# A change to a kernel

A Trainium2 kernel in raw Bass. Each change is traced through the code before it is run; then its result is given, and at the end why.

## The inputs

From the reference program:

~~~python
D_MODEL = 1024
BATCH = 1
SEQ = 1024
DEPTH = 2
N_EVEN = (DEPTH + 1) // 2
N_ODD = DEPTH // 2
MLA_HEADS = 8
MLA_NOPE = 64
MLA_ROPE = 32
MLA_V = 64
MLA_Q_RANK = 256
MLA_KV_RANK = 128
MLA_COLS = MLA_Q_RANK + MLA_KV_RANK + MLA_ROPE
MLA_SCALE = (MLA_NOPE + MLA_ROPE) ** -0.5
Q_BLOCK = 128
GDN_HEADS = 8
GDN_DK = 64
GDN_DV = 64
GDN_CONV = 4
GDN_CHUNK = 64
GDN_QKV = GDN_HEADS * (2 * GDN_DK + GDN_DV)
GDN_COLS = GDN_QKV + 2 * GDN_HEADS + GDN_HEADS * GDN_DV
HY_IN = MLA_COLS + GDN_COLS
HY_MIX = MLA_HEADS * MLA_V + GDN_HEADS * GDN_DV
RET_HEADS = 8
RET_DK = D_MODEL // RET_HEADS
RET_DV = 2 * D_MODEL // RET_HEADS
RET_CHUNK = 128
RET_IN = RET_HEADS * (2 * RET_DK + 2 * RET_DV)
RET_MIX = RET_HEADS * RET_DV
N_GROUPS = 4
EXPERTS_PER_GROUP = 8
N_EXPERTS = N_GROUPS * EXPERTS_PER_GROUP
TOP_K_IN_GROUP = 2
EXPERT_FF = 512
MOE_BLOCK = 128
ROPE_BASE = 10000.0
LN_EPS = 1e-5
RMS_EPS = 1e-6
DEEPNORM_ALPHA = (2.0 * DEPTH) ** 0.25
N_MOD = 6
~~~

The reference program's inputs, by name, type and shape:

~~~text
x: float32 [1, 1024, 1024]
c: float32 [1, 1024]
positions: int32 [1, 1024]
ada_w: float32 [2, 1024, 6144]
ada_b: float32 [2, 6144]
ln_mix_g: float32 [2, 1024]
ln_mix_b: float32 [2, 1024]
ln_ffn_g: float32 [2, 1024]
ln_ffn_b: float32 [2, 1024]
hy_w_in: float32 [1, 1024, 2480]
mla_q_norm: float32 [1, 256]
mla_w_uq: float32 [1, 256, 768]
mla_kv_norm: float32 [1, 128]
mla_w_ukv: float32 [1, 128, 1024]
gdn_conv_w: float32 [1, 4, 1536]
gdn_a_log: float32 [1, 8]
gdn_dt_bias: float32 [1, 8]
gdn_norm: float32 [1, 64]
hy_w_out: float32 [1, 1024, 1024]
ret_w_in: float32 [1, 1024, 6144]
ret_gn_g: float32 [1, 2048]
ret_gn_b: float32 [1, 2048]
ret_w_out: float32 [1, 2048, 1024]
moe_w_group: float32 [2, 1024, 4]
moe_b_group: float32 [2, 4]
moe_w_expert: float32 [2, 1024, 32]
moe_b_expert: float32 [2, 32]
moe_w_gate: float32 [2, 32, 1024, 512]
moe_w_up: float32 [2, 32, 1024, 512]
moe_w_down: float32 [2, 32, 512, 1024]
~~~

## The kernel

This version passes the check below. Parts that the changes do not touch are left out, as marked.

~~~python
import math
from contextlib import ExitStack
import numpy as np
import concourse.bass as bass
from concourse import mybir
from concourse.alu_op_type import AluOpType as ALU
P = 128
D = 1024
T = 1024
NT = T // P
KD = D // P
DEPTH = 2
NMOD = 6
# ... lines 14 to 17 left out
HEADS = 8
# ... lines 19 to 22 left out
GD = 64
CONV = 4
QKV = HEADS * 3 * GD
CT = QKV // P
HY_IN = MLA_COLS + QKV + 2 * HEADS + HEADS * GD
RDK, RDV = 128, 256
RET_MIX = HEADS * RDV
NG, EPG = 4, 8
NE = NG * EPG
# ... lines 32 to 37 stand in the diff
STEADY = NE - 1
NBLK = SPARE + PAIRS // CAP + NE
NBLK = -(-NBLK // UNIT) * UNIT
NFREQ = RDK // 2
NVEC = DEPTH * NMOD
FIRST = 2
F32 = mybir.dt.float32
BF16 = mybir.dt.bfloat16
I32 = mybir.dt.int32
# ... lines 47 to 49 left out
class Chain:
    def __init__(self, eng, sem, base=0):
        self.eng, self.sem, self.base, self.n = eng, sem, base, 0
    def mark(self, ins):
        ins.then_inc(self.sem, 1)
# ... lines 55 to 58 left out
class Program:
    def __init__(self, nc, io):
        self.nc, self.io = nc, io
        self.keep = ExitStack()
        self.stages, self.left, self.cleared = 0, [], []
    def sb(self, ctx, name, shape, dt=F32):
        return ctx.enter_context(self.nc.sbuf_tensor(name, shape, dt))
    def ps(self, ctx, name, shape, dt=F32):
        return ctx.enter_context(self.nc.psum_tensor(name, shape, dt))
# ... lines 68 to 76 left out
    def keep_warm(self, pe, bank, n):
        for _ in range(n):
            pe.matmul(bank, self.ident[:, :], self.cos[:, :, :].rearrange("p t f -> p (t f)"), start=True, stop=True,
                      skip_group_check=True)
    def clear_left(self):
        nums = [h.num for h in self.left]
        if nums:
            self.nc.clear_and_free_semaphores(list(self.left))
            self.cleared.append((self.stages, [self.nc.alloc_semaphore(f"cleared_{n}", num=n) for n in nums]))
# ... lines 86 to 91 left out
        return ctx.enter_context(self.nc.Block(no_gpsimd_drain=True))
def ada_panel(io, v, kk):
    layer, m = v // NMOD, v % NMOD
    return io["ada_w"][layer, kk * P:(kk + 1) * P, m * D:(m + 1) * D]
def constants(g, x, hw):
    nc, io = g.nc, g.io
    k = g.keep
    g.ident = g.sb(k, "ident", [P, P])
    g.ones = g.sb(k, "ones", [P, P])
    g.upto = g.sb(k, "upto", [P, P])
    g.before = g.sb(k, "before", [P, P])
# ... lines 103 to 115 left out
    g.quarter = g.sb(k, "quarter", [P, 1])
    NV = DEPTH * NMOD * KD
    with ExitStack() as ctx:
# ... lines 119 to 129 left out
        turn = g.sb(ctx, "turn", [P, NT, NFREQ])
        turn_i = g.sb(ctx, "turn_i", [P, NT, NFREQ], I32)
        wada = g.sb(ctx, "wada", [P, FIRST, KD, D])
        part = g.sb(ctx, "part", [P, D])
# ... lines 134 to 267 left out
class Turn:
    def __init__(self, g, ctx, tag, layer, which, norm=None):
# ... lines 270 to 272 left out
        self.shift, self.scale = g.mod[:, layer, 3 * which, :], g.mod[:, layer, 3 * which + 1, :]
# ... lines 274 to 278 left out
    def fold(self, dve):
        shift, scale = self.plain
        gain, bias = (self.g.ln[:, n, :] for n in self.norm)
# ... lines 282 to 286 left out
        for half, out in enumerate((self.act_out, self.dve_out)):
# ... lines 288 to 293 left out
    def scalar(self, act, t, out):
# ... lines 295 to 297 left out
        for kk in range(4):
            ins = act.activation(out[:, kk, :], self.pt[0][:, kk * P:(kk + 1) * P], ACT.Identity,
                                 bias=self.shift[:, kk:kk + 1], scale=self.scale[:, kk:kk + 1])
        ins.then_inc(self.act_out, 1)
    def vector(self, dve, t, out):
        dve.wait_ge(self.turned, 2 * t + 2)
        for kk in range(4, 8):
            ins = dve.tensor_scalar(out[:, kk, :], self.pt[1][:, (kk - 4) * P:(kk - 3) * P],
# ... lines 306 to 325 left out
def bc(ap, shape):
    return ap.to_broadcast(list(shape))
class GatedDelta:
    def __init__(self, g, ctx):
        sb = lambda name, shape: g.sb(ctx, "gd_" + name, shape)
# ... lines 331 to 345 left out
def gdn_convolve(g, o, d, cw):
    nc, io = g.nc, g.io
    H = HEADS
    NQK = 2 * H * GD // P
    with ExitStack() as ctx:
# ... lines 351 to 465 left out
        def _(dve):
# ... lines 467 to 486 left out
            def conv(m):
# ... lines 488 to 494 left out
                for back in range(1, CONV):
                    ins = dve.scalar_tensor_tensor(out=a[:, back:], in0=x[:, 0:T - back],
# ... lines 497 to 579 left out
class HybridWeights:
    def __init__(self, g, ctx):
        self.NA = MLA_COLS + 2 * HEADS
        right = lambda name, n: ctx.enter_context(g.nc.sbuf_tensor("hi_" + name, [P, KD, n], F32, side="right"))
# ... lines 584 to 593 left out
    nc, io = g.nc, g.io
# ... lines 595 to 798 left out
    nc, io = g.nc, g.io
    NB = T // P
# ... lines 801 to 868 left out
            def turn(n):
                i = ITEMS[n][1]
                pe.wait_ge(normed, n + 1)
                for b in range(halves[n]):
                    h = halves_before[n] + b
                    if h >= 2:
                        pe.wait_ge(pTok, h - 1)
                    for j in range(4 * b, min(4 * b + 4, i + 1)):
                        mm = pe.transpose(pt[h % 2][:, (j - 4 * b) * P:(j - 4 * b + 1) * P],
                                          p[n % 2][:, j * P:(j + 1) * P], g.ident[:, :])
                    mm.then_inc(turned, 1)
# ... lines 880 to 985 left out
def delta_rule(g, o, d):
    nc = g.nc
    H, C, B = HEADS, P, 16
    W = H * GD
    with ExitStack() as ctx:
        sb = lambda name, shape, dt=F32: g.sb(ctx, "dr_" + name, shape, dt)
# ... lines 992 to 995 left out
        LT, AT = ring("LT", 3, [P, H, C]), ring("AT", 3, [P, H, C])
        kdec, v = ring("kdec", 4, [P, H, GD]), ring("v", 3, [P, H, GD])
        U, X, XT = ring("U", 2, [64, B, B]), ring("X", 2, [64, B, B]), ring("XT", 2, [64, B, B])
# ... lines 999 to 1008 left out
        bank = [g.ps(ctx, f"dr_b{i}", [P, 512]) for i in range(8)]
# ... lines 1010 to 1012 left out
        S = dict(zip(names, g.sems(ctx, "dr", *names)))
# ... lines 1014 to 1489 left out
        self.NX, self.NZ, self.turn, self.normed = NX, NZ, turn, normed
        self.g, self.x_dram, self.out_dram = g, x_dram, out_dram
        self.gain_row, self.bias_row = gain, bias
        self.gate = g.mod[:, layer, gate, :]
        sb = lambda name, shape: g.sb(ctx, f"{tag}_{name}", shape)
# ... lines 1495 to 1507 left out
        self.S = dict(zip(names, g.sems(ctx, tag, *names)))
        self.x_in = g.sems(ctx, tag, *[f"x_in{i}" for i in range(self.NX)])
# ... lines 1510 to 1539 left out
        for kk in range(KD):
# ... lines 1541 to 1544 left out
        for half in range(2):
# ... lines 1546 to 1565 left out
        S, z = self.S, self.z[t % self.NZ]
# ... lines 1567 to 1591 left out
        S, r = self.S, self.rstd[:, t:t + 1]
# ... lines 1593 to 1598 left out
        S, x = self.S, self.x[t % self.NX][:, :]
# ... lines 1600 to 1606 left out
        S, z = self.S, self.z[t % self.NZ]
# ... lines 1608 to 1612 left out
        dve.tensor_tensor(z[:, :], z[:, :], self.bias_b[:, :], ALU.add).then_inc(S["done"], 1)
    def scalar(self, act):
        S = self.S
# ... lines 1616 to 1627 left out
class Router:
    N = NG + NE
    def __init__(self, g, ctx, tag, layer):
        self.g, self.io, self.layer = g, g.io, layer
        right = lambda name, shape: ctx.enter_context(g.nc.sbuf_tensor(f"{tag}_{name}", shape, F32, side="right"))
        self.w, self.bias = right("w", [P, KD, self.N]), right("bias", [P, self.N])
        self.L = right("L", [P, NT, self.N])
        self.w_in, self.b_in, self.sums, self.copied_first, self.copied, self.back, self.done = g.sems(
            ctx, tag, "w_in", "b_in", "sums", "copied_first", "copied", "back", "done")
    def loads(self, sp):
        io, layer = self.io, self.layer
# ... lines 1639 to 1645 left out
    BATCHES = ((0, 2), (4, 1), (6, 1))
    COLUMNS = (0, 512, 256)
    def place(self, t):
        for n, (first, count) in enumerate(self.BATCHES):
# ... lines 1650 to 1653 left out
        first, count = self.BATCHES[n]
# ... lines 1655 to 1658 left out
        for kk in range(KD):
# ... lines 1660 to 1665 left out
    def copy_half(self, eng, copy, n, h, rows, bank):
        first, count = self.BATCHES[n]
        row, col = self.place(first + h * count)
        part, cols = slice(row, row + self.N), slice(col, col + count * P)
        eng.wait_ge(self.sums, n + 1)
        copy(rows[part, cols], bank[part, cols]).then_inc(self.copied if n else self.copied_first, 1)
    def turn_batch(self, pe, n, bank, rows):
        first, count = self.BATCHES[n]
# ... lines 1674 to 1676 left out
        for t in range(first, first + 2 * count):
            row, col = self.place(t)
            part = slice(row, row + self.N)
# ... lines 1680 to 1683 left out
    def add_bias(self, dve, n, bank):
        first, count = self.BATCHES[n]
# ... lines 1686 to 1692 left out
def mix_out(g, tag, mixT, nk, w, x_dram, out_dram, layer, router, mix_dram=None, normed=None):
    nc, io = g.nc, g.io
# ... lines 1695 to 1699 left out
        turn = Turn(g, ctx, f"{tag}t", layer, 1, norm=(layer, 2 + layer))
# ... lines 1701 to 1703 left out
        py = [g.ps(ctx, f"{tag}_py{i}", [P, D]) for i in range(3)]
# ... lines 1705 to 1792 left out
        for width in (RDK, RDK, RDV, RDV):
# ... lines 1794 to 1798 left out
        for off, width, cols in self.parts:
# ... lines 1800 to 1803 left out
def retention(g, mix_dram, rw):
    nc, io = g.nc, g.io
# ... lines 1806 to 1814 left out
    with ExitStack() as ctx:
        sb = lambda name, shape, dt=F32: g.sb(ctx, f"ret_{name}", shape, dt)
# ... lines 1817 to 1820 left out
        bias = sb("bias", [P, HEADS, RDV])
# ... lines 1822 to 1840 left out
        pa, pb, pc, pd = (g.ps(ctx, f"ret_p{n}", [P, 512]) for n in "abcd")
# ... lines 1842 to 1847 left out
        S = dict(zip(names, g.sems(ctx, "ret", *names)))
        stored = g.sems(ctx, "ret", *[f"stored{i}" for i in range(4)])
        block = g.stage(ctx)
        before = lambda s: max(s, 0)
        after = lambda s: s + 1
        def left(p, upper):
            return g.hT[:, KH:KD, (2 * p + upper) * P:(2 * p + upper + 1) * P]
        def first(p, upper):
# ... lines 1856 to 1969 left out
            def turn(s):
                pe.wait_ge(S["roped"], 6 * s + 6)
                pe.wait_ge(S["turnc"], before(s))
                for i in range(2):
                    mm = pe.transpose(p_turn[:, i * P:(i + 1) * P], qkr[s % 4][:, i, :], g.ident[:, :])
                mm.then_inc(S["turned"], 1)
# ... lines 1976 to 2035 left out
        def _(act):
# ... lines 2037 to 2043 left out
            def take(s):
                h = s // NT
                if s % 2 == 0:
                    act.wait_ge(S["one_two"], s // 2 + 1)
                    src = pa
                    act.wait_ge(S["out"], before(s - 3))
                    act.copy(proj[s % 4][:, V0:HW], pa[:, V0:HW])
                else:
                    act.wait_ge(S["c21"], s // 2 + 1)
                    src = proj[s % 4]
                act.wait_ge(S["roped"], max(6 * (s - 1), 0))
                for i in range(2):
                    ins = act.activation(qk[s % 2][:, i, :], src[:, i * RDK:(i + 1) * RDK], ACT.Copy,
                                         scale=decay[:, i, h:h + 1])
                ins.then_inc(S["taken"], 1)
# ... lines 2059 to 2096 left out
        def _(dve):
# ... lines 2098 to 2135 left out
            def free(s):
# ... lines 2137 to 2198 left out
                if chunk:
                    finish(e + 1)
                if new:
                    rope(2 * Q)
class Routing:
    def __init__(self, g, ctx, tag):
# ... lines 2205 to 2217 stand in the diff
    NH = 4
    with ExitStack() as ctx:
        sb = lambda name, shape, dt=F32: g.sb(ctx, f"{tag}_{name}", shape, dt)
        iota, tok = g.iota, g.tok
        slot = sb("slot", [P, 2, NT])
        pairf = sb("pairf", [P, NBLK])
        diag = sb("diag", [P, KD, P])
        gm, gs, gi, m1, m2, ex, tw = (sb(n, [P, NT]) for n in "gm gs gi m1 m2 ex tw".split())
        first = sb("first", [P, 2, NT])
# ... lines 2227 to 2230 left out
        C = sb("C", [P, NE, NT + 1])
# ... lines 2232 to 2237 left out
        rank = sb("rank", [P, NT, NE])
        st = sb("st", [P, 2, NT, NE])
        hi_i = sb("hi_i", [P, 2, NT], I32)
        lo, hi = sb("lo", [P, 2, NT]), sb("hi", [P, 2, NT])
        A = [sb(f"A{i}", [P, P]) for i in range(NH)]
        B = sb("B", [P, 2, NT, NBLK])
# ... lines 2244 to 2257 stand in the diff
        def _(sp):
            ew.first_loads(sp)
        @block.gpsimd
        def _(pool):
            pool.memset(zero[:, :], 0.0).then_inc(S["zeroed"], 1)
            pool.memset(C[:, :, 0], 0.0).then_inc(S["zeroed"], 1)
            pool.memset(later[:, :, :], 1.0).then_inc(S["zeroed"], 1)
            pool.wait_ge(S["zeroed"], 3)
            pool.memset(later[:, :, 0:1], 0.0).then_inc(S["zeroed"], 1)
            pool.memset(tokf[:, :], float(4 * PAIRS)).then_inc(S["zeroed"], 1)
            pool.memset(B[:, :, :, 0:SPARE], 0.0).then_inc(S["zeroed"], 1)
            pool.memset(bes[:, 0:SPARE], 0.0).then_inc(S["zeroed"], 1)
# ... lines 2270 to 2279 stand in the diff
            pe.wait_ge(S["onehot"], 1)
            pe.matmul(pr[:, 0:NT * NE], g.before[:, :], C[:, :, 1:NT + 1], start=True, stop=False)
            pe.matmul(pr[:, 0:NT * NE], g.ones[:, :], Cp[:, :, 0:NT], start=False, stop=True)
            pe.matmul(pr[:, NT * NE:(NT + 1) * NE], g.ones[:, :], Cp[:, :, NT], start=True, stop=True)\
                .then_inc(S["ranked"], 1)
            g.keep_warm(pe, pl[:, :], 6)
            for n in range(2 * NT):
# ... lines 2287 to 2292 stand in the diff
                               stop=True, skip_group_check=True)
            for c in range(4):
                mm = pe.matmul(pgate4[c * REST:(c + 1) * REST, 0:D // 4], g.ones[:, 0:REST], diag[:, 2 * c:2 * c + 2, :],
                               start=True, stop=True, skip_group_check=True)
            mm.then_inc(S["gated"], 1)
            pe.wait_ge(S["paired"], 1)
            for c in range(2):
                pe.matmul(pl[c * LOW:(c + 1) * LOW, 0:NBLK], g.ident[:, 0:LOW], pairf[:, :], start=True, stop=True,
                          skip_group_check=True)
            for c in range(4):
                mm = pe.matmul(pl[c * REST:(c + 1) * REST, NBLK:2 * NBLK], g.ident[:, LOW:CAP], pairf[:, :], start=True,
                               stop=True, skip_group_check=True)
            mm.then_inc(S["dealt"], 1)
        @block.scalar
        def _(act):
            act.wait_ge(S["grp"], 1)
            act.activation(t4[:, :, :], t4[:, :, :], ACT.Exp).then_inc(S["gexp"], 1)
# ... lines 2310 to 2316 stand in the diff
            act.wait_ge(S["gated"], 1)
            act.copy(r.gate[:, :], pgate[:, :]).then_inc(S["gatec"], 1)
            act.copy(r.gate4[:, :], pgate4[:, 0:D // 4]).then_inc(S["gatec"], 1)
        @block.vector
        def _(dve):
            ch = Chain(dve, S["steps"])
            tt = lambda out, a, b, op: ch.do(dve.tensor_tensor(out, a, b, op))
# ... lines 2324 to 2338 left out
            dve.tensor_tensor(t4[:, :, :], G, c3(gm[:, :], NG), ALU.subtract).then_inc(S["grp"], 1)
# ... lines 2340 to 2351 left out
            dve.wait_ge(S["zeroed"], 8)
            tt(C[:, :, 1:NT + 1].rearrange("p e t -> p t e"), O[:, 0, :, :], O[:, 1, :, :], ALU.add)
            ch.do(dve.tensor_tensor_scan(flat(Cp[:, :, :]), flat(later[:, :, :]), flat(C[:, :, :]), 0.0, ALU.mult, ALU.add))
            dve.sem_inc(S["onehot"], 1)
            dve.tensor_tensor(ex[:, :], m2[:, :], m1[:, :], ALU.subtract).then_inc(S["diff"], 1)
            dve.wait_ge(S["gexp"], 1)
            red(gs[:, :], t4[:, :, :], ALU.add)
            ch.do(dve.reciprocal(gs[:, :], gs[:, :]))
            dve.wait_ge(S["dexp"], 1)
# ... lines 2361 to 2364 left out
            dve.wait_ge(S["ranked"], 1)
# ... lines 2366 to 2380 left out
            dve.tensor_tensor(B[:, :, :, SPARE:NBLK].rearrange("p k t n -> p (k t) n"),
                              bc(iota[:, 0:NBLK - SPARE].unsqueeze(1), [P, 2 * NT, NBLK - SPARE]),
                              bc(flat(hi[:, :, :]).unsqueeze(2), [P, 2 * NT, NBLK - SPARE]), ALU.is_equal).then_inc(S["hit"], 1)
            for n in range(2 * NT):
                t, k = n // 2, n % 2
                if n >= NH:
                    dve.wait_ge(S["placed"], n - NH + 1)
                dve.tensor_scalar(A[n % NH][:, :], iota[:, :], lo[:, k, t:t + 1], tok[:, k, t:t + 1], ALU.is_equal,
                                  ALU.mult).then_inc(S["hit"], 1)
            tt(be[:, :, :], bc(iota[0:1, 0:NX].unsqueeze(2), [1, NX, NE]), bc(cum[0:1, :].unsqueeze(1), [1, NX, NE]),
               ALU.is_ge)
            dve.wait_ge(S["placed"], 2 * NT)
            ts(pairf[:, :], pk[:, 0:NBLK], 0.5, float(4 * PAIRS), ALU.is_lt, ALU.mult)
            dve.scalar_tensor_tensor(out=pairf[:, :], in0=pk[:, 0:NBLK], scalar=-1.0, in1=pairf[:, :],
# ... lines 2395 to 2403 stand in the diff
            ch.do(dve.tensor_copy(r.expert[:, :], bes[:, :]))
            for i in range(2):
                ts(usf[:, i:i + 1], cum[0:1, NE - 1:NE], float((NE + SPARE, (SPARE + STEADY) // UNIT)[i]), None, ALU.add)
            ch.do(dve.tensor_copy(r.used[:, :], usf[:, :]))
            dve.wait_ge(S["dealt"], 1)
            ts(r.dest[:, 0, :], pl[:, 0:NBLK], 2.0, g.low_half[:, 0:1], ALU.mult, ALU.add)
            ts(r.dest[:, 1, :], pl[:, NBLK:2 * NBLK], 4.0, g.quarter[:, 0:1], ALU.mult, ALU.add)
class ExpertWeights:
    def __init__(self, g, ctx, tag, layer):
        io = g.io
        self.gu = [g.sb(ctx, f"{tag}_gu{u}", [P, 2, KD, FF]) for u in range(UNIT)]
        self.d = [g.sb(ctx, f"{tag}_d{u}", [P, FF // P, D]) for u in range(UNIT)]
        self.gu_in = g.sems(ctx, tag, *[f"gu_in{u}" for u in range(UNIT)])
# ... lines 2417 to 2431 stand in the diff
            if n == 0:
                self.load_d(sp, (n + SPARE) % UNIT, n)
    def second_loads(self, sp):
        for n in range(1, UNIT):
            if n > 1:
                self.load_gu(sp, (n + SPARE) % UNIT, n)
            self.load_d(sp, (n + SPARE) % UNIT, n)
def experts(g, tag, r, ew, x_dram, y_dram, layer):
    nc, io = g.nc, g.io
    KF = FF // P
    FH, DH = FF // 2, D // 2
    FQ, DQ = FF // 4, D // 4
# ... lines 2444 to 2464 stand in the diff
        block = g.stage(ctx)
        FIRST_UNITS = 2
        STARTING = [(m, u) for m in range(FIRST_UNITS) for u in range(UNIT) if m * UNIT + u >= SPARE]
        LAST_UNIT = (SPARE + STEADY) // UNIT - 1
        END = (LAST_UNIT, UNIT - 1)
# ... lines 2470 to 2474 left out
        def reach(eng, sem, value):
            if not isinstance(value, int) or value > 0:
                eng.wait_ge(sem, value)
        def nth(m, u):
            return m * UNIT + u - (SPARE - 1)
        def held(m, u):
            return m + 1 if u >= SPARE else m
        def tail_nth(p):
            return p - (SPARE - 1)
        def tail_held(p):
            return p - (TAIL - LAST_UNIT - 1)
        def following(m, u):
            return (m, u + 1) if u < UNIT - 1 else (m + 1, 0)
        def preceding(m, u):
            return (m, u - 1) if u else (m - 1, UNIT - 1)
# ... lines 2490 to 2492 left out
        def _(sp):
            def gate_up_weights(m, u, e):
                sp.wait_ge(S["gu_a"], nth(m, u) - UNIT)
                sp.wait_ge(S["gu_b"], nth(m, u) - UNIT)
                ew.load_gu(sp, u, e)
            def down_weights(m, u, e):
# ... lines 2499 to 2505 stand in the diff
                down_weights(m, u, nth(m, u) - 1)
            with sp.Fori(FIRST_UNITS, LAST_UNIT + 1) as m:
                now = [sp.value_load(expert[0:1, bass.ds(m, 1), u], min_val=0, max_val=NE - 1) for u in range(UNIT)]
                for u in range(UNIT + 1):
                    if u < UNIT:
# ... lines 2511 to 2513 left out
            with sp.Fori(TAIL, places_end(sp)) as p:
                e = sp.value_load(r.expert[0:1, bass.ds(p, 1)], min_val=0, max_val=NE - 1)
                sp.wait_ge(S["gu_free"], tail_held(p) - 1)
                ew.load_gu(sp, 0, e)
                sp.wait_ge(S["d_free"], tail_held(p) - 1)
# ... lines 2519 to 2541 stand in the diff
            quarters = y_dram.rearrange("r (c n) -> (r c) n", c=4)
            dest = r.dest[:, :, :].rearrange("p s (m u) -> p m u s", u=UNIT)
            def rows_out(u):
                pool.sem_inc(S["asked"], 1)
                for s, (rows, parts) in enumerate(((halves, 2), (quarters, 4))):
                    pool.indirect_dma_start(out=rows, out_offset=bass.IndirectOffsetOnAxis(ap=didx[u][:, s:s + 1], axis=0),
                                            in_=y[u][s][:, :], in_offset=None, bounds_check=parts * PAIRS - 1,
                                            oob_is_err=False).then_inc(slots["stored"][u], 16)
            def scatter(m, u):
                pool.wait_ge(S["ya"], nth(m, u))
                pool.wait_ge(S["yb"], nth(m, u))
                pool.tensor_copy(didx[u][:, :], dest[:, bass.ds(m, 1), u, :].rearrange("p a s -> p (a s)"))\
                    .then_inc(slots["didxd"][u], 1)
                pool.wait_ge(slots["didxd"][u], held(m, u))
                rows_out(u)
            def tail_scatter(p):
                pool.wait_ge(S["ya"], tail_nth(p))
                pool.wait_ge(S["yb"], tail_nth(p))
                pool.tensor_copy(didx[0][:, :], r.dest[:, :, bass.ds(p, 1)].rearrange("p s a -> p (s a)"))\
# ... lines 2561 to 2566 stand in the diff
                        gather(m, u)
                        scatter(m - 1, u)
            with pool.Fori(3, LAST_UNIT + 1) as m:
                for u in range(UNIT):
                    gather(m, u)
                    scatter(m - 1, u)
            gather(LAST_UNIT + 1, 0)
            for u in range(UNIT):
                scatter(LAST_UNIT, u)
            with pool.Fori(TAIL, places_end(pool)) as p:
                tail_gather(p + 1)
# ... lines 2578 to 2640 stand in the diff
                with pe.If(second > 0):
                    down_rest(u).then_inc(S["down_b"], 1)
                with pe.Else():
                    pe.sem_inc(S["down_b"], 1)
            def is_full(m, u):
                return pe.value_load(full[0:1, bass.ds(m, 1), u], min_val=0, max_val=1)
# ... lines 2647 to 2653 stand in the diff
            def rest_gates(u, second):
                with pe.If(second > 0):
                    gate_up_rest(u).then_inc(S["gu_b"], 1)
                with pe.Else():
                    pe.sem_inc(S["gu_b"], 1)
            def block_of(m, u, prior=None, first=False):
                mb, ub = preceding(m, u)
                low_gates(u, held(m, u), nth(m, u))
                if prior is None and not first:
                    prior = is_full(mb, ub)
# ... lines 2664 to 2676 stand in the diff
                prior = block_of(m, u, prior, (m, u) == STARTING[0])
            with pe.Fori(FIRST_UNITS, LAST_UNIT + 1) as m:
# ... lines 2679 to 2717 stand in the diff
                for u in range(UNIT):
# ... lines 2719 to 2749 stand in the diff
                    dve.wait_ge(S[down], n)
                    if s and u == 0:
                        dve.sem_inc(S["d_free"], 1)
# ... lines 2753 to 2780 stand in the diff
    NR, NB = 4, 3
    with ExitStack() as ctx:
        sb = lambda name, shape: g.sb(ctx, f"{tag}_{name}", shape)
        if not ahead:
            gain_b, bias_b = sb("gain_b", [P, D]), sb("bias_b", [P, D])
# ... lines 2786 to 2792 left out
        py = [g.ps(ctx, f"{tag}_py{i}", [P, D]) for i in range(NB)]
        turn = Turn(g, ctx, f"{tag}t", layer + 1, 0, norm=(4, 5)) if ahead else None
        names = "vec_in weighed summed added stat moments rooted rstdd nmrd normed done".split()
        S = dict(zip(names, g.sems(ctx, tag, *names)))
# ... lines 2797 to 2802 left out
        def _(sp):
            for t in range(NT):
# ... lines 2805 to 2811 left out
                sp.dma_start(x[t % NR][:, :], x_dram[t * P:(t + 1) * P, :]).then_inc(r_in[t % NR], 16)
                if t == 1 and not ahead:
                    sp.dma_start(gain_b[:, :], io["ln_ffn_g"][layer].partition_broadcast(P)).then_inc(S["vec_in"], 16)
                    sp.dma_start(bias_b[:, :], io["ln_ffn_b"][layer].partition_broadcast(P)).then_inc(S["vec_in"], 16)
# ... lines 2816 to 2894 left out
        def _(act):
            for n in range(NT + 1):
# ... lines 2897 to 2901 left out
                if turn and n < NT:
# ... lines 2903 to 2906 left out
                    act.activation(z[n % NR][:, :], py[n % NB][:, :], ACT.Identity, bias=nmr[:, n:n + 1],
                                   scale=rstd[:, n:n + 1]).then_inc(S["normed"], 1)
# ... lines 2909 to 2915 left out
def moe(g, tag, x_dram, out_dram, layer, logits, router, following=None):
    with ExitStack() as ctx:
        r = Routing(g, ctx, tag)
        with ExitStack() as ectx:
            ew = ExpertWeights(g, ectx, f"{tag}w", layer)
# ... lines 2921 to 2928 left out
def build(nc, io, out):
# ... lines 2930 to 2932 left out
    g.y_dram = nc.dram_tensor("expert_rows", [PAIRS, D], F32).ap()
# ... lines 2934 to 2943 left out
        g.x_in, = g.sems(xctx, "m0", "x_all")
# ... lines 2945 to 2989 left out
    arrays, io = {}, {}
# ... lines 2991 to 2993 left out
        io[name] = nc.dram_tensor(f"in_{name}_dram", a.shape, _mybir.dt.from_np(a.dtype), kind="ExternalInput").ap()
# ... lines 2995 to 2998 left out
~~~

## The check

Each version is built for the chip and then run in the instruction-level simulator with its race detector on. The run must end, and the outputs must be finite and agree with the reference within bounds. A version can fail by a data race, a semaphore race, a deadlock, NaN or inf, wrong values, a read of memory that it has not written, or a refusal by the build. The simulator fills memory that was never written with NaN and refuses most reads of bytes that still belong to an earlier tile.

## Change 1, to the kernel above

~~~diff
--- before.py
+++ after.py
@@ -32,6 +32,7 @@
 FF = 512
 PAIRS = 2 * T
 LOW, REST = 64, 32
+SETS = 3
 CAP = LOW + REST
 UNIT = 3
 SPARE = 2
@@ -2205,13 +2206,21 @@
         self.weight = g.sb(ctx, f"{tag}_weight", [P, NT, 2])
         self.gate = g.sb(ctx, f"{tag}_gate", [P, D // 2])
         self.gate4 = g.sb(ctx, f"{tag}_gate4", [P, D // 4])
-        self.xg = [g.sb(ctx, f"{tag}_xg{u}", [P, D]) for u in range(UNIT)]
+        self.xg = [g.sb(ctx, f"{tag}_xg{u}", [P, SETS, D // 4]) for u in range(UNIT)]
         self.x_in = g.sems(ctx, tag, *[f"x_in{u}" for u in range(UNIT)])
         self.dest = g.sb(ctx, f"{tag}_dest", [P, 2, NBLK], I32)
-        self.token = g.sb(ctx, f"{tag}_token", [P, NBLK + UNIT], I32)
+        self.token = g.sb(ctx, f"{tag}_token", [P, SETS, NBLK + UNIT], I32)
         self.full = g.sb(ctx, f"{tag}_full", [1, NBLK], I32)
         self.expert = g.sb(ctx, f"{tag}_expert", [1, NBLK], I32)
         self.used = g.sb(ctx, f"{tag}_used", [1, 2], I32)
+    def gather(self, pool, u, places, x_dram):
+        quarters = x_dram.rearrange("t (c n) -> (t c) n", c=4)
+        for j in range(SETS):
+            pool.indirect_dma_start(out=self.xg[u][:, j, :], out_offset=None, in_=quarters,
+                                    in_offset=bass.IndirectOffsetOnAxis(ap=places(j), axis=0),
+                                    bounds_check=4 * T - 1, oob_is_err=False).then_inc(self.x_in[u], 16)
+    def gather_first(self, pool, x_dram):
+        self.gather(pool, SPARE % UNIT, lambda j: self.token[:, j, SPARE:SPARE + 1], x_dram)
 def route(g, tag, r, layer, ew, L, x_dram):
     nc, io = g.nc, g.io
     BIG = 99.0
@@ -2244,14 +2253,16 @@
         NX = NBLK - SPARE - NE
         be = sb("be", [1, NX, NE])
         bes = sb("bes", [1, NBLK])
-        tokf = sb("tokf", [P, NBLK + UNIT])
+        NB = NBLK + UNIT
+        tokf = sb("tokf", [P, NB])
         usf = sb("usf", [1, 2])
         pl = g.ps(ctx, f"{tag}_pl", [P, 512])
         pr = g.ps(ctx, f"{tag}_pr", [P, 512])
         pk = g.ps(ctx, f"{tag}_pk", [P, 512])
+        ptok = g.ps(ctx, f"{tag}_ptok", [P, 512])
         pgate = g.ps(ctx, f"{tag}_pgate", [P, 512])
         pgate4 = g.ps(ctx, f"{tag}_pgate4", [P, 512])
-        names = "zeroed steps grp gexp diff dexp onehot ranked hit placed tokens paired dealt diagd gated gatec blanked".split()
+        names = "zeroed steps grp gexp diff dexp onehot ranked hit placed tokens tokfd tokdealt paired dealt diagd gated gatec blanked".split()
         S = dict(zip(names, g.sems(ctx, tag, *names)))
         block = g.stage(ctx)
         @block.sync
@@ -2270,10 +2281,7 @@
             pool.tensor_scalar(slot0[:, :], iota[:, 0:NE], float(CAP), float(CAP * (NE - 1)), ALU.mult, ALU.subtract)                .then_inc(S["zeroed"], 1)
             pool.wait_ge(S["blanked"], UNIT)
             pool.wait_ge(S["tokens"], 1)
-            for s in range(SPARE, SPARE + UNIT):
-                pool.indirect_dma_start(out=r.xg[s % UNIT][:, :], out_offset=None, in_=x_dram,
-                                        in_offset=bass.IndirectOffsetOnAxis(ap=r.token[:, s:s + 1], axis=0),
-                                        bounds_check=T - 1, oob_is_err=False).then_inc(r.x_in[s % UNIT], 16)
+            r.gather_first(pool, x_dram)
         @block.tensor
         def _(pe):
             g.keep_warm(pe, pl[:, :], 8)
@@ -2287,6 +2295,13 @@
                 pe.wait_ge(S["hit"], n + 2)
                 pe.matmul(pk[:, 0:NBLK], A[n % NH][:, :], B[:, n % 2, n // 2, :], start=(n == 0), stop=(n == 2 * NT - 1))\
                     .then_inc(S["placed"], 1)
+            pe.wait_ge(S["tokfd"], 1)
+            for j in range(SETS):
+                for q in range(4):
+                    mm = pe.matmul(ptok[q * REST:(q + 1) * REST, j * NB:(j + 1) * NB],
+                                   g.ident[:, j * REST:(j + 1) * REST], tokf[:, :], start=True, stop=True,
+                                   skip_group_check=True)
+            mm.then_inc(S["tokdealt"], 1)
             pe.wait_ge(S["diagd"], 1)
             for c in range(2):
                 mm = pe.matmul(pgate[c * 64:c * 64 + 64, :], g.ones[:, 0:64], diag[:, 4 * c:4 * c + 4, :], start=True,
@@ -2310,7 +2325,8 @@
             act.wait_ge(S["diff"], 1)
             act.activation(ex[:, :], ex[:, :], ACT.Exp).then_inc(S["dexp"], 1)
             for b in range(UNIT):
-                act.activation(r.xg[b][:, :], bc(g.ones[:, 0:1], [P, D]), ACT.Copy, scale=0.0).then_inc(S["blanked"], 1)
+                act.activation(r.xg[b][:, :, :].rearrange("p j n -> p (j n)"), bc(g.ones[:, 0:1], [P, SETS * D // 4]), ACT.Copy,
+                               scale=0.0).then_inc(S["blanked"], 1)
             for kk in range(KD):
                 ins = act.activation(diag[:, kk, :], g.ident[:, :], ACT.Copy, scale=g.mod[:, layer, 5, kk:kk + 1])
             ins.then_inc(S["diagd"], 1)
@@ -2395,9 +2411,11 @@
                                      op0=ALU.add, op1=ALU.add).then_inc(S["paired"], 1)
             ts(tokf[:, 0:NBLK], pk[:, 0:NBLK], T + 0.5, float(-T), ALU.is_gt, ALU.mult)
             dve.wait_ge(S["paired"], 1)
-            tt(tokf[:, 0:NBLK], tokf[:, 0:NBLK], pairf[:, :], ALU.add)
-            dve.tensor_copy(r.token[:, :], tokf[:, :]).then_inc(S["tokens"], 1)
+            dve.tensor_tensor(tokf[:, 0:NBLK], tokf[:, 0:NBLK], pairf[:, :], ALU.add).then_inc(S["tokfd"], 1)
             red(bes[:, NE + SPARE:NBLK], be[:, :, :], ALU.add)
+            dve.wait_ge(S["tokdealt"], 1)
+            dve.tensor_scalar(r.token[:, :, :].rearrange("p j n -> p (j n)"), ptok[:, 0:SETS * NB], 4.0,
+                              g.quarter[:, 0:1], ALU.mult, ALU.add).then_inc(S["tokens"], 1)
             ts(r.full[:, :], pk[LOW:LOW + 1, 0:NBLK], 0.5, None, ALU.is_gt)
             ch.do(dve.tensor_copy(bes[:, SPARE:NE + SPARE], iota[0:1, 0:NE]))
             ts(bes[:, NE + SPARE:NBLK], bes[:, NE + SPARE:NBLK], float(NE - 1), None, ALU.min)
@@ -2417,15 +2435,14 @@
         self.d_in = g.sems(ctx, tag, *[f"d_in{u}" for u in range(UNIT)])
         self.gate_w = io["moe_w_gate"][layer].rearrange("e (p k) f -> e p k f", p=P)
         self.up_w = io["moe_w_up"][layer].rearrange("e (p k) f -> e p k f", p=P)
-        self.down_w = io["moe_w_down"][layer].rearrange("e (h p j) n -> e h p j n", p=P, j=2)
+        self.down_w = io["moe_w_down"][layer].rearrange("e (p k) n -> e p k n", p=P)
     def load_gu(self, sp, u, e):
         one = lambda ap: ap.rearrange("a p k n -> (a p) k n")
         sp.dma_start(self.gu[u][:, 0, :, :], one(self.gate_w[bass.ds(e, 1)])).then_inc(self.gu_in[u], 16)
         sp.dma_start(self.gu[u][:, 1, :, :], one(self.up_w[bass.ds(e, 1)])).then_inc(self.gu_in[u], 16)
     def load_d(self, sp, u, e):
-        for h in range(2):
-            sp.dma_start(self.d[u][:, 2 * h:2 * h + 2, :], self.down_w[bass.ds(e, 1), h].rearrange("a p j n -> (a p) j n"))\
-                .then_inc(self.d_in[u], 16)
+        sp.dma_start(self.d[u][:, :, :], self.down_w[bass.ds(e, 1)].rearrange("a p k n -> (a p) k n"))\
+            .then_inc(self.d_in[u], 16)
     def first_loads(self, sp):
         for n in range(2):
             self.load_gu(sp, (n + SPARE) % UNIT, n)
@@ -2444,21 +2461,18 @@
     shift, scale = g.ffn_mod[:, layer, 0, :], g.ffn_mod[:, layer, 1, :]
     with ExitStack() as ctx:
         sb = lambda name, shape, dt=F32: g.sb(ctx, f"{tag}_{name}", shape, dt)
-        idx = [sb(f"idx{u}", [P, 1], I32) for u in range(UNIT)]
+        idx = [sb(f"idx{u}", [P, SETS], I32) for u in range(UNIT)]
         didx = [sb(f"didx{u}", [P, 2], I32) for u in range(UNIT)]
         xg = r.xg
         xT = [sb(f"xT{u}", [P, KD, CAP]) for u in range(UNIT)]
-        hs = [sb("hs0", [P, FH]), sb("hs1", [P, FQ])]
-        hid = [sb("hid0", [P, FH]), sb("hid1", [P, FQ])]
-        hidT = sb("hidT", [P, 2 * 2 * CAP])
-        hidT_low = hidT[:, 0:4 * LOW].rearrange("p (j h t) -> p j h t", j=2, h=2)
-        hidT_rest = hidT[:, 4 * LOW:4 * CAP].rearrange("p (j h t) -> p j h t", j=2, h=2)
+        hs = [sb("hs0", [P, 2, FQ]), sb("hs1", [P, FQ])]
+        hid = [sb("hid0", [P, 2, FQ]), sb("hid1", [P, FQ])]
+        hidT = [sb("hidT0", [P, KF, LOW]), sb("hidT1", [P, KF, REST])]
         y = [[sb(f"y{u}_0", [P, DH]), sb(f"y{u}_1", [P, DQ])] for u in range(UNIT)]
-        px = [g.ps(ctx, f"{tag}_px{i}", [P, 512]) for i in range(2)]
         pgu = [g.ps(ctx, f"{tag}_pgu{s}", [P, 512]) for s in range(2)]
-        ph = g.ps(ctx, f"{tag}_ph", [P, 512])
         pd = [g.ps(ctx, f"{tag}_pd{s}", [P, 512]) for s in range(2)]
-        names = "xt_a xt_b xa xd gu_a gu_b silu_a silu_b hid_a hid_b ht hTd down_a down_b ya yb asked left cleared gu_free d_free".split()
+        low_gu = pgu[0][:, :].rearrange("p (n c) -> p n c", n=2)
+        names = "xt xa gu_a gu_b silu_a silu_b hid_a hid_b hT_a hT_b down_a down_b ya yb asked left cleared gu_free d_free".split()
         S = dict(zip(names, g.sems(ctx, tag, *names)))
         slots = {n: g.sems(ctx, tag, *[f"{n}{u}" for u in range(UNIT)]) for n in "idxd didxd stored".split()}
         slots["x_in"] = r.x_in
@@ -2499,7 +2513,7 @@
                 sp.wait_ge(S["down_a"], nth(m, u) - UNIT)
                 sp.wait_ge(S["down_b"], nth(m, u) - UNIT)
                 ew.load_d(sp, u, e)
-            sp.wait_ge(slots["x_in"][SPARE % UNIT], 16)
+            sp.wait_ge(slots["x_in"][SPARE % UNIT], 16 * SETS)
             ew.second_loads(sp)
             for m, u in STARTING[UNIT:]:
                 gate_up_weights(m, u, nth(m, u) - 1)
@@ -2519,23 +2533,22 @@
                 ew.load_d(sp, 0, e)
         @block.gpsimd
         def _(pool):
-            tk = r.token[:, :].rearrange("p (m u) -> p m u", u=UNIT)
+            tk = r.token[:, :, :].rearrange("p j (m u) -> p m u j", u=UNIT)
             def rows_in(u):
                 pool.sem_inc(S["asked"], 1)
-                pool.indirect_dma_start(out=xg[u][:, :], out_offset=None, in_=x_dram,
-                                        in_offset=bass.IndirectOffsetOnAxis(ap=idx[u][:, :], axis=0),
-                                        bounds_check=T - 1, oob_is_err=False)\
-                    .then_inc(slots["x_in"][u], 16)
+                r.gather(pool, u, lambda j: idx[u][:, j:j + 1], x_dram)
             def gather(m, u):
-                pool.wait_ge(slots["x_in"][u], held(m - 1, u) * 16)
-                pool.wait_ge(S["xt_b"], nth(m, u) - UNIT)
-                pool.tensor_copy(idx[u][:, :], tk[:, bass.ds(m, 1), u]).then_inc(slots["idxd"][u], 1)
+                pool.wait_ge(slots["x_in"][u], held(m - 1, u) * 16 * SETS)
+                pool.wait_ge(S["xt"], nth(m, u) - UNIT)
+                pool.tensor_copy(idx[u][:, :], tk[:, bass.ds(m, 1), u, :].rearrange("p a j -> p (a j)"))\
+                    .then_inc(slots["idxd"][u], 1)
                 pool.wait_ge(slots["idxd"][u], held(m - 1, u))
                 rows_in(u)
             def tail_gather(p):
-                pool.wait_ge(slots["x_in"][0], tail_held(p - 1) * 16)
-                pool.wait_ge(S["xt_b"], tail_nth(p - 1))
-                pool.tensor_copy(idx[0][:, :], r.token[:, bass.ds(p, 1)]).then_inc(slots["idxd"][0], 1)
+                pool.wait_ge(slots["x_in"][0], tail_held(p - 1) * 16 * SETS)
+                pool.wait_ge(S["xt"], tail_nth(p - 1))
+                pool.tensor_copy(idx[0][:, :], r.token[:, :, bass.ds(p, 1)].rearrange("p j a -> p (j a)"))\
+                    .then_inc(slots["idxd"][0], 1)
                 pool.wait_ge(slots["idxd"][0], tail_held(p - 1))
                 rows_in(0)
             halves = y_dram.rearrange("r (c n) -> (r c) n", c=2)
@@ -2561,6 +2574,8 @@
                     .then_inc(slots["didxd"][0], 1)
                 pool.wait_ge(slots["didxd"][0], tail_held(p))
                 rows_out(0)
+            for s in range(SPARE + 1, SPARE + UNIT):
+                r.gather(pool, s % UNIT, lambda j: r.token[:, j, s:s + 1], x_dram)
             for m in range(1, 3):
                 for u in range(UNIT):
                     if m * UNIT + u >= SPARE + UNIT:
@@ -2578,63 +2593,40 @@
                 tail_scatter(p)
         @block.tensor
         def _(pe):
-            def turn(m, u):
-                turn_rows(u, held(m, u), nth(m, u))
-            def turn_rows(u, landed, n):
-                pe.wait_ge(slots["x_in"][u], landed * 16)
-                for half in range(2):
-                    reach(pe, S["xd" if half else "xa"], n - 1)
-                    for j in range(4):
-                        kk = 4 * half + j
-                        mm = pe.transpose(px[half][:, j * CAP:(j + 1) * CAP], xg[u][0:CAP, kk:D:KD],
-                                          g.ident[0:CAP, 0:CAP])
-                    mm.then_inc(S["xt_b"] if half else S["xt_a"], 1)
             def gate_up_low(u):
                 for kk in range(KD):
-                    for h in range(2):
-                        mm = pe.matmul(pgu[0][h * LOW:(h + 1) * LOW, :], xT[u][:, kk, 0:LOW],
-                                       ew.gu[u][:, :, kk, h * FH:(h + 1) * FH], start=(kk == 0),
-                                       stop=(kk == KD - 1), skip_group_check=True)
+                    for n in range(2):
+                        for q in range(4):
+                            mm = pe.matmul(pgu[0][q * REST:(q + 1) * REST, n * 2 * FQ:(n + 1) * 2 * FQ],
+                                           xT[u][:, kk, n * REST:(n + 1) * REST],
+                                           ew.gu[u][:, :, kk, q * FQ:(q + 1) * FQ], start=(kk == 0 and n == 0),
+                                           stop=(kk == KD - 1), skip_group_check=True)
                 return mm
             def gate_up_rest(u):
                 for kk in range(KD):
-                    for c in range(2):
-                        for h in range(2):
-                            q, f = 2 * c + h, h * FH + c * FQ
-                            mm = pe.matmul(pgu[1][q * REST:(q + 1) * REST, 0:2 * FQ], xT[u][:, kk, LOW:CAP],
-                                           ew.gu[u][:, :, kk, f:f + FQ], start=(kk == 0),
-                                           stop=(kk == KD - 1), skip_group_check=True)
+                    for q in range(4):
+                        mm = pe.matmul(pgu[1][q * REST:(q + 1) * REST, 0:2 * FQ], xT[u][:, kk, LOW:CAP],
+                                       ew.gu[u][:, :, kk, q * FQ:(q + 1) * FQ], start=(kk == 0),
+                                       stop=(kk == KD - 1), skip_group_check=True)
                 return mm
-            def hid_turn(n):
-                pe.wait_ge(S["hid_a"], n)
-                pe.wait_ge(S["hid_b"], n)
-                reach(pe, S["hTd"], n - 1)
-                for j in range(2):
-                    pe.transpose(ph[:, j * P:(j + 1) * P], hid[0][:, j:FH:2], g.ident[:, :])
-                for j in range(2):
-                    for c in range(2):
-                        part = slice(c * 64, (c + 1) * 64)
-                        mm = pe.matmul(ph[part, 4 * LOW + j * 2 * REST:4 * LOW + (j + 1) * 2 * REST],
-                                       hid[1][part, j:FQ:2], g.ident[part, part], start=True, stop=True,
-                                       skip_group_check=True)
-                mm.then_inc(S["ht"], 1)
             def down_low(u):
                 for k in range(KF):
                     for h in range(2):
-                        mm = pe.matmul(pd[0][h * LOW:(h + 1) * LOW, :], hidT_low[:, k % 2, k // 2, :],
+                        mm = pe.matmul(pd[0][h * LOW:(h + 1) * LOW, :], hidT[0][:, k, :],
                                        ew.d[u][:, k, h * DH:(h + 1) * DH], start=(k == 0), stop=(k == KF - 1),
                                        skip_group_check=True)
                 return mm
             def down_rest(u):
                 for k in range(KF):
                     for q in range(4):
-                        mm = pe.matmul(pd[1][q * REST:(q + 1) * REST, 0:DQ], hidT_rest[:, k % 2, k // 2, :],
+                        mm = pe.matmul(pd[1][q * REST:(q + 1) * REST, 0:DQ], hidT[1][:, k, :],
                                        ew.d[u][:, k, q * DQ:(q + 1) * DQ], start=(k == 0), stop=(k == KF - 1),
                                        skip_group_check=True)
                 return mm
             def downs(u, landed, n, second):
-                pe.wait_ge(ew.d_in[u], landed * 32)
-                pe.wait_ge(S["hTd"], n)
+                pe.wait_ge(ew.d_in[u], landed * 16)
+                pe.wait_ge(S["hT_a"], n)
+                pe.wait_ge(S["hT_b"], n)
                 reach(pe, S["ya"], n - 1)
                 reach(pe, S["yb"], n - 1)
                 down_low(u).then_inc(S["down_a"], 1)
@@ -2647,7 +2639,6 @@
             def low_gates(u, landed, n):
                 pe.wait_ge(ew.gu_in[u], landed * 32)
                 pe.wait_ge(S["xa"], n)
-                pe.wait_ge(S["xd"], n)
                 reach(pe, S["hid_a"], n - 1)
                 reach(pe, S["hid_b"], n - 1)
                 gate_up_low(u).then_inc(S["gu_a"], 1)
@@ -2664,13 +2655,9 @@
                 second = is_full(m, u)
                 rest_gates(u, second)
                 if not first:
-                    hid_turn(nth(mb, ub))
-                turn(*following(m, u))
-                if not first:
                     downs(ub, held(mb, ub), nth(mb, ub), prior)
                 return second
             g.keep_warm(pe, pgu[0][:, :], 4)
-            turn(*STARTING[0])
             pe.wait_ge(S["cleared"], 2)
             prior = None
             for m, u in STARTING:
@@ -2679,39 +2666,33 @@
                 for u in range(UNIT):
                     prior = block_of(m, u, prior if u else None)
             prior = is_full(*END)
-            hid_turn(nth(*END))
             downs(END[1], held(*END), nth(*END), prior)
             with pe.Fori(TAIL, places_end(pe)) as p:
                 low_gates(0, tail_held(p), tail_nth(p))
                 second = pe.value_load(r.full[0:1, bass.ds(p, 1)], min_val=0, max_val=1)
                 rest_gates(0, second)
-                hid_turn(tail_nth(p))
-                turn_rows(0, tail_held(p + 1), tail_nth(p + 1))
                 downs(0, tail_held(p), tail_nth(p), second)
         @block.scalar
         def _(act):
-            def take(u, n, free):
-                act.wait_ge(S["xt_a"], n)
-                reach(act, S["gu_a"], free)
-                reach(act, S["gu_b"], free)
-                for j in range(4):
-                    ins = act.activation(xT[u][:, j, :], px[0][:, j * CAP:(j + 1) * CAP], ACT.Identity,
-                                         bias=shift[:, j:j + 1], scale=scale[:, j:j + 1])
+            def take(u, n):
+                act.wait_ge(S["xt"], n)
+                for kk in range(KD):
+                    ins = act.activation(xT[u][:, kk, :], xT[u][:, kk, :], ACT.Identity, bias=shift[:, kk:kk + 1],
+                                         scale=scale[:, kk:kk + 1])
                 ins.then_inc(S["xa"], 1)
             def silus(u, n):
                 act.wait_ge(S["gu_a"], n)
                 reach(act, S["hid_a"], n - 1)
-                act.activation(hs[0][:, :], pgu[0][:, 0:FH], ACT.Silu).then_inc(S["silu_a"], 1)
+                act.activation(hs[0][:, :, :], low_gu[:, :, 0:FQ], ACT.Silu).then_inc(S["silu_a"], 1)
                 act.wait_ge(S["gu_b"], n)
                 if u == 0:
                     act.sem_inc(S["gu_free"], 1)
                 reach(act, S["hid_b"], n - 1)
                 act.activation(hs[1][:, :], pgu[1][:, 0:FQ], ACT.Silu).then_inc(S["silu_b"], 1)
             def block_of(m, u):
+                take(following(m, u)[1], nth(*following(m, u)))
                 silus(u, nth(m, u))
-                n = nth(*following(m, u))
-                take(following(m, u)[1], n, n - UNIT)
-            take(STARTING[0][1], 1, 0)
+            take(STARTING[0][1], 1)
             for m, u in STARTING:
                 block_of(m, u)
             with act.Fori(FIRST_UNITS, LAST_UNIT + 1) as m:
@@ -2719,31 +2700,34 @@
                     block_of(m, u)
             with act.Fori(TAIL, places_end(act)) as p:
                 silus(0, tail_nth(p))
-                take(0, tail_nth(p + 1), tail_nth(p))
+                take(0, tail_nth(p + 1))
             for u in range(1, UNIT):
                 act.wait_ge(slots["stored"][u], held(LAST_UNIT, u) * 32)
             act.wait_ge(slots["stored"][0], first_slot_blocks(act) * 32)
             act.sem_inc(S["left"], 1)
         @block.vector
         def _(dve):
-            def take(u, n, free):
-                dve.wait_ge(S["xt_b"], n)
+            def turn(u, landed, n, free):
+                dve.wait_ge(slots["x_in"][u], landed * 16 * SETS)
                 reach(dve, S["gu_a"], free)
                 reach(dve, S["gu_b"], free)
-                for j in range(4):
-                    ins = dve.tensor_scalar(xT[u][:, 4 + j, :], px[1][:, j * CAP:(j + 1) * CAP], scale[:, 4 + j:5 + j],
-                                            shift[:, 4 + j:5 + j], ALU.mult, ALU.add)
-                ins.then_inc(S["xd"], 1)
+                dve.transpose(xT[u][:, :, :].rearrange("p b (j s) -> p j b s", j=SETS),
+                              xg[u][:, :, :].rearrange("p j (i b) -> p j b i", b=KD)).then_inc(S["xt"], 1)
             def hidden(n):
-                for s, (silu, done, width) in enumerate((("silu_a", "hid_a", FH), ("silu_b", "hid_b", FQ))):
-                    dve.wait_ge(S[silu], n)
-                    reach(dve, S["ht"], n - 1)
-                    dve.tensor_tensor(hid[s][:, :], hs[s][:, :], pgu[s][:, width:2 * width], ALU.mult).then_inc(S[done], 1)
-            def hid_copy(n):
-                dve.wait_ge(S["ht"], n)
+                dve.wait_ge(S["silu_a"], n)
+                reach(dve, S["hT_a"], n - 1)
+                dve.tensor_tensor(hid[0][:, :, :], hs[0][:, :, :], low_gu[:, :, FQ:2 * FQ], ALU.mult).then_inc(S["hid_a"], 1)
+                dve.wait_ge(S["silu_b"], n)
+                reach(dve, S["hT_b"], n - 1)
+                dve.tensor_tensor(hid[1][:, :], hs[1][:, :], pgu[1][:, FQ:2 * FQ], ALU.mult).then_inc(S["hid_b"], 1)
+            def hidden_turn(n):
                 reach(dve, S["down_a"], n - 1)
+                dve.wait_ge(S["hid_a"], n)
+                dve.transpose(hidT[0][:, :, :].rearrange("p k (n s) -> p n k s", n=2),
+                              hid[0][:, :, :].rearrange("p n (i k) -> p n k i", k=KF)).then_inc(S["hT_a"], 1)
                 reach(dve, S["down_b"], n - 1)
-                dve.tensor_copy(hidT[:, :], ph[:, 0:4 * CAP]).then_inc(S["hTd"], 1)
+                dve.wait_ge(S["hid_b"], n)
+                dve.transpose(hidT[1][:, :, :], hid[1][:, :].rearrange("p (i k) -> p k i", k=KF)).then_inc(S["hT_b"], 1)
             def gate_rows(u, used, n):
                 reach(dve, slots["stored"][u], (used - 1) * 32)
                 for s, (down, done, width) in enumerate((("down_a", "ya", DH), ("down_b", "yb", DQ))):
@@ -2753,28 +2737,27 @@
                     dve.tensor_tensor(y[u][s][:, :], pd[s][:, 0:width], (r.gate if s == 0 else r.gate4)[:, :], ALU.mult)\
                         .then_inc(S[done], 1)
             def block_of(m, u, first=False):
-                mb, ub = preceding(m, u)
-                n = nth(*following(m, u))
+                mf, uf = following(m, u)
+                turn(uf, held(mf, uf), nth(mf, uf), nth(mf, uf) - UNIT)
+                hidden(nth(m, u))
+                hidden_turn(nth(m, u))
                 if not first:
-                    hid_copy(nth(mb, ub))
-                take(following(m, u)[1], n, n - UNIT)
-                hidden(nth(m, u))
-                if not first:
+                    mb, ub = preceding(m, u)
                     gate_rows(ub, held(mb, ub), nth(mb, ub))
             for bank in (pgu[1], pd[1]):
                 dve.memset(bank[:, :], 0.0).then_inc(S["cleared"], 1)
-            take(STARTING[0][1], 1, 0)
+            m, u = STARTING[0]
+            turn(u, held(m, u), 1, 0)
             for n, (m, u) in enumerate(STARTING):
                 block_of(m, u, n == 0)
             with dve.Fori(FIRST_UNITS, LAST_UNIT + 1) as m:
                 for u in range(UNIT):
                     block_of(m, u)
-            hid_copy(nth(*END))
             gate_rows(END[1], held(*END), nth(*END))
             with dve.Fori(TAIL, places_end(dve)) as p:
                 hidden(tail_nth(p))
-                hid_copy(tail_nth(p))
-                take(0, tail_nth(p + 1), tail_nth(p))
+                hidden_turn(tail_nth(p))
+                turn(0, tail_held(p + 1), tail_nth(p + 1), tail_nth(p))
                 gate_rows(0, tail_held(p), tail_nth(p))
 def combine(g, tag, r, y_dram, x_dram, out_dram, layer, ahead=None):
     nc, io = g.nc, g.io
~~~

### Trace

1. Hunks in order.
   - Constants: `SETS = 3`.
   - `Routing`: `xg[u]` becomes [P,3,256] and `token` [P,3,NBLK+3]. New `gather` makes three indirect DMAs, each adding 16 to `x_in[u]`.
   - `route`: new bank `ptok`, sems `tokfd` and `tokdealt`, 12 matmuls, a reshaped blank, and `token` computed from PSUM. Only slot 2 is gathered there.
   - `ExpertWeights`: `down_w` becomes `(p k)`, with one DMA per load.
   - `experts`: `px`, `ph` and the PE transposes go. `hs`, `hid`, `hidT` are reshaped. `xt`, `hT_a`, `hT_b` replace `xt_a/xt_b/xd/ht/hTd`. The `x_in` and `d_in` thresholds change, and DVE transposes and the new block orders come in.

2. Sizes. NBLK is 2+21+32 = 55, rounded to 57, so NB = 60. `ptok` uses 3*60 = 180 of 512 columns. `route` prints six banks and `experts` four. `xg` shrinks by 1 KiB per slot, more than `token` (+480 B) and `idx` add, and `hidT` keeps 384 words. Space is not the issue.

3. Are the token numbers right? Matmul (j,q) puts `tokf[32j+s, n]` at `ptok[32q+s, 60j+n]`. Each has `start=True, stop=True` and nothing accumulates, so a later clear of the quadrant's bits harms nothing. DVE then forms 4*token + `quarter[p]`. The kept `r.dest` line uses `quarter` on the same four-quadrant layout, so partition 32q+s addresses row 4*token+q of the quarters view. Blank places hold 8191 (pk 0, minus 1, plus 8192), giving at least 32764. Padding columns hold 8192, giving 32768 or more. Both exceed `4 * T - 1` = 4095 and are skipped.

4. Is `tokf` complete when PE reads it? The first `ts` goes through the chain, the add incs `tokfd`, and PE waits for it. Columns 57..59 come from the Pool memset. The printed `zeroed` increments are zero, C, later, later0, tokf, B, bes and slot0, which is 8, and DVE waited for 8 earlier. That order reaches PE through `tokfd`.

5. Does `route` cycle? PE goes placed, `tokfd`, `tokdealt`, `diagd`, `gated`, `paired`, `dealt`. DVE incs `paired` and then `tokfd`, waits `tokdealt`, and later waits `dealt`. ScalarE reaches `diagd` without waiting on any of these. No cycle.

6. Blanking covers [P, 768] per slot, and Pool waits `blanked` 3 before the first gather. Slots 0 and 1 are gathered in the next stage, after that wait. The lambda over `s` is called inside the same iteration, so s = 3 gives slot 0 and s = 4 gives slot 1.

7. Do the counts of `x_in` agree? Slot 2 holds 48 after `route`. Place 5 = (1,2) waits held(0,2)*48 = 48 and `xt` ≥ 4-3 = 1. Place 6 = (2,0) waits held(1,0)*48 = 48 and `xt` ≥ 2. A middle trip (5,1), nth 15, waits held(4,1)=4, so 192, and `xt` ≥ 12. The DVE turn waits `landed * 16 * SETS`. The next gather into that slot is issued only after that turn's `xt`, so no later DMA can fill an earlier count. That also protects `xg` from overwriting. `idx[u]` is rewritten only after the DMAs that read it have landed.

8. Does the copy into `idx` pick the right elements? `tk` splits 60 columns into m=20, u=3 and keeps j last. `[ds(m,1), u, :]` gives three values at step 60, shape [P,3] once the size-1 dim is folded, the same form as `didx`. The last index (11,0) is column 33, and the 60 columns leave spare ones beyond NBLK for the tail's p+1.

9. Layout of the first transpose. `xg[32q+s, j, i*8+b]` is token 32j+s, feature 256q+8i+b. Each 32x32 block (j,b) puts it at `xT[32q+i, b, 32j+s]`, which is feature 8p+b at partition p. `gate_w` is `(p k)` with k=8, so it matches, and the old `kk:D:KD` slices gave the same layout, so shift and scale stay right. Both operands have three free dims, 3x8x32, and every innermost run is 32. The VectorE page gives 32×32 blocks from SBUF to SBUF, which fits. The Trainium skill does not say whether fp32 is accepted, so some doubt about the builder remains.

10. Gate/up low: can the split bank lose sums? Order is kk, n, q. At kk=0, n=0 each of the four quadrants gets `start=True` once, clearing the whole bank there. At kk=0, n=1 the write to columns 256..511 has no start, finds clear bits and overwrites. From kk=1 both halves add. This is the PSUM page's idiom of `first_mm` only on the first matmul in that bank and quadrant, with disjoint columns. `keep_warm` bits are cleared by that start.

11. Hidden layout. `hid[0][32q+s, n, 4i+k]` is token 32n+s, feature 128q+4i+k. The transpose gives `hidT[0][32q+i, k, 32n+s]`, row 4p+k. New `down_w` is `(p k)` with k=4, so the rows agree. `hidT[1]` follows the same rule with s as token 64+s, and `gate_up_rest` now uses q*FQ as well. The outputs in `pd` keep their old halves and quarters, so `gate`, `gate4` and `dest` still fit.

12. Does `pgu[1]` get read unwritten when a rest is skipped? Its memset incs `cleared`, PE waits 2 before the first gates, and silu waits `gu_b`. The values are finite. The transposed `hidT[1]` is then unused.

13. `xT` hazards. DVE writes block n after `gu_a`, `gu_b` ≥ n-3. ScalarE rewrites in place after `xt` ≥ n, and PE reads after `xa` ≥ n. Removing `xd` is sound because ScalarE now does all eight kk. In the tail only slot 0 is used: the turn for p+1 waits free = tail_nth(p), so the gates of p are finished.

14. `hid` and `hidT` hazards. `hidden(n)` waits hT n-1 and overwrites `hid`. `hidden_turn(n)` waits `down_a/b` n-1 and `hid` n, so the DVE read-after-write has its semaphore. `hs` is refilled after hid n-1, and the gates of n+1 wait for hid n. `pd` reuse waits `ya/yb`. No bank has two engines in it at once.

15. Deadlock, middle block n.
   - PE: gates n (xa n, hid n-1), then downs n-1 (hT n-1, ya n-2).
   - ScalarE: take n+1 (xt n+1), then silus n.
   - DVE: turn n+1 (x_in, gu n-2), hidden n, hidden_turn n (down n-1), gate_rows n-1.
   - ya n-2 is made in DVE's block n-1, after PE's downs n-2. Gates n precede downs n-1 on PE, so silu n can come.
   - Pool gathers n+1 after scattering n-3, whose ya comes in DVE block n-2.

   First block: turn 2 needs only x_in[0] = 48, and free = -1 is skipped. Last: turn (11,0) is served by `gather(LAST_UNIT + 1, 0)`, issued before the scatters of unit 10. Tail: gather p+1 needs xt p, already made, and scatter p needs gate_rows p after turn p+1. It moves.

16. Weights. `load_d` makes one increment of 16 and `downs` waits landed*16. Reloads wait for down n-3 or `d_free`. SP waits 48 on slot 2 before `second_loads`, all from `route`. None of the removed semaphore names appears in the printed lines that remain.

17. Forecast. No ordering or layout fault was found. The riskiest new access is the DVE transpose into `xT[u]`, closed by `landed * 16 * SETS` and the two `reach` lines on `gu_a` and `gu_b`. The doubt left is whether the builder takes an fp32 block transpose over these three-dim patterns. The version is expected to pass.

Verdict before the run: it passes the check (chance of passing: 84 in 100).

### Result

The version passed the check. It also gave the right result on a Trainium2 chip.

## Why change 1 passed

A near version failed with a data race:

~~~text
PsumBankConflict: PSUM bank conflict (core 0): DVE READ(f0r_pl) and the earlier PE WRITE(f0r_pl) both use PSUM bank 0, partitions 0-31, and nothing orders them: the earlier instruction is PE instruction #3322 and engine DVE is only synchronized with PE instructions through #3313.
Prior Instruction I-8812 :  PE Matmult out=[dt.float32@f0r_pl_set+57:[[512, 32], [1, 57]]] in=[dt.float32@f0r_pairf_set:[[57, 128], [1, 57]], dt.float32@ident_set+64:[[128, 128], [1, 32]]] start_tensor_calc=True stop_tensor_calc=True tile_size=(128, 32) tile_position=(0, 0) 
[cut]
~~~

From that version to this one:

~~~diff
--- before.py
+++ after.py
@@ -2260,4 +2260,5 @@
         pr = g.ps(ctx, f"{tag}_pr", [P, 512])
         pk = g.ps(ctx, f"{tag}_pk", [P, 512])
+        ptok = g.ps(ctx, f"{tag}_ptok", [P, 512])
         pgate = g.ps(ctx, f"{tag}_pgate", [P, 512])
         pgate4 = g.ps(ctx, f"{tag}_pgate4", [P, 512])
@@ -2298,5 +2299,5 @@
             for j in range(SETS):
                 for q in range(4):
-                    mm = pe.matmul(pl[q * REST:(q + 1) * REST, P + j * NB:P + (j + 1) * NB],
+                    mm = pe.matmul(ptok[q * REST:(q + 1) * REST, j * NB:(j + 1) * NB],
                                    g.ident[:, j * REST:(j + 1) * REST], tokf[:, :], start=True, stop=True,
                                    skip_group_check=True)
@@ -2414,5 +2415,5 @@
             red(bes[:, NE + SPARE:NBLK], be[:, :, :], ALU.add)
             dve.wait_ge(S["tokdealt"], 1)
-            dve.tensor_scalar(r.token[:, :, :].rearrange("p j n -> p (j n)"), pl[:, P:P + SETS * NB], 4.0,
+            dve.tensor_scalar(r.token[:, :, :].rearrange("p j n -> p (j n)"), ptok[:, 0:SETS * NB], 4.0,
                               g.quarter[:, 0:1], ALU.mult, ALU.add).then_inc(S["tokens"], 1)
             ts(r.full[:, :], pk[LOW:LOW + 1, 0:NBLK], 0.5, None, ALU.is_gt)
@@ -2599,5 +2600,5 @@
                             mm = pe.matmul(pgu[0][q * REST:(q + 1) * REST, n * 2 * FQ:(n + 1) * 2 * FQ],
                                            xT[u][:, kk, n * REST:(n + 1) * REST],
-                                           ew.gu[u][:, :, kk, q * FQ:(q + 1) * FQ], start=(kk == 0),
+                                           ew.gu[u][:, :, kk, q * FQ:(q + 1) * FQ], start=(kk == 0 and n == 0),
                                            stop=(kk == KD - 1), skip_group_check=True)
                 return mm
~~~

The easiest place to break is the PSUM bank for the dealt token numbers. PE signals `tokdealt` and goes on: two `pgate` matmuls, four `pgate4` matmuls, then, once `paired` holds, the `dealt` matmuls into `pl`. DVE increments `paired` before its `tokdealt` wait, so those writes can overlap its token read. The passing version reads `ptok[:, 0:SETS * NB]`, a bank those later matmuls never write; DVE's own reads of `pl` wait for `dealt`.

The near version dealt the tokens into `pl[..., P + j * NB:P + (j + 1) * NB]` and read them there. The message names a PE write to `f0r_pl` at column 57, 57 wide, tile position (0, 0): the first REST matmul of `dealt`. Counting matmuls only, it stands 2 + 4 + 2 + 1 = 9 after the last token matmul, which fits #3313 to #3322. The DVE read is likely the `r.token` `tensor_scalar`. The columns are disjoint, 57 to 113 against 128 to 307, but bank and partitions 0-31 are shared.

The deciding rule is in the message and in the Trainium skill's PSUM page: two engines' accesses must be ordered per bank and quadrant, not per address.

The trace in hindsight. But the place that broke in the near version was closed only by implication: step 2 counts `ptok` as a bank, step 3 settles its values and step 5 lists the order `tokdealt`, `diagd`, `gated`, `paired`, `dealt`, yet none asks whether the `dealt` writes meet DVE's token read. Step 14's bank remark concerns `experts`. Step 10 properly closes the other real risk, the shared zero region of `pgu[0]`, through `start=(kk == 0 and n == 0)`. Step 9's open doubt, an fp32 block transpose over three free dims, is settled for these patterns by the build and the right result on the chip. Step 3 takes the left-out value of `quarter` from its use in `r.dest`, and step 15's tail rests on left-out lines for `TAIL`; the run bears both out.

To carry over. When a new PE result is read by DVE while PE continues with further matmuls, list every later PE write until PE waits on a signal that DVE gives after that read, and check that none lands in the same PSUM bank and quadrant, even at other columns.
